# A change to a kernel

A Trainium2 kernel in Tile. Each change is traced through the code before it is run; then its result is given, and at the end why.

## The reference

~~~python
import jax, jax.numpy as jnp
from jax import lax
import numpy as np
D_MODEL = 1024
BATCH = 1
SEQ = 2048
DEPTH = 2
N_A_LAYERS = DEPTH // 2
N_B_LAYERS = DEPTH - N_A_LAYERS
CHUNK = 128
A_EXPAND = 2
A_WIDTH = A_EXPAND * D_MODEL
A_GROUPS = 16
A_GROUP_DIM = A_WIDTH // A_GROUPS
HEAD_DIM = 64
N_Q_HEADS = D_MODEL // HEAD_DIM
N_KV_HEADS = max(1, N_Q_HEADS // 8)
Q_PER_KV = N_Q_HEADS // N_KV_HEADS
B_WIDTH = N_Q_HEADS * HEAD_DIM
KV_WIDTH = N_KV_HEADS * HEAD_DIM
WINDOW = 128
ROPE_THETA = 10000.0
EPS = 1e-5
kernel_name = "yoco_gmlp_swa_sink_hybrid"
def rms_norm(x, g):
    xf = x.astype(jnp.float32)
    y = xf * lax.rsqrt(jnp.mean(xf * xf, axis=-1, keepdims=True) + EPS) * g.astype(jnp.float32)
    return y.astype(x.dtype)
def layer_norm(x, g, b):
    xf = x.astype(jnp.float32)
    mu = jnp.mean(xf, axis=-1, keepdims=True)
    xc = xf - mu
    var = jnp.mean(xc * xc, axis=-1, keepdims=True)
    y = xc * lax.rsqrt(var + EPS) * g.astype(jnp.float32) + b.astype(jnp.float32)
    return y.astype(x.dtype)
def rotary(x, pos):
    dh = x.shape[-1]
    inv_freq = ROPE_THETA ** (-jnp.arange(0, dh, 2, dtype=jnp.float32) / dh)
    ang = pos[:, None] * inv_freq[None, :]
    cos = jnp.cos(ang)[None, :, None, :].astype(x.dtype)
    sin = jnp.sin(ang)[None, :, None, :].astype(x.dtype)
    x1, x2 = jnp.split(x, 2, axis=-1)
    return jnp.concatenate([x1 * cos - x2 * sin, x2 * cos + x1 * sin], axis=-1)
def band(t):
    b, s, h, d = t.shape
    blk = t.reshape(b, s // CHUNK, CHUNK, h, d)
    prev = jnp.concatenate([jnp.zeros_like(blk[:, :1]), blk[:, :-1]], axis=1)
    return jnp.concatenate([prev, blk], axis=2)
def gmlp_mixer(h, w_in, ln_g, ln_b, ws, bs, w_out):
    b, s, _ = h.shape
    nc = s // CHUNK
    z = h @ w_in
    u, v, g = jnp.split(z, 3, axis=-1)
    v = layer_norm(v, ln_g, ln_b)
    v = v.reshape(b, nc, CHUNK, A_GROUPS, A_GROUP_DIM)
    causal = jnp.tril(jnp.ones((CHUNK, CHUNK), dtype=bool))
    wsm = jnp.where(causal[None], ws, jnp.zeros_like(ws)).astype(v.dtype)
    sv = jnp.einsum('gts,bcsgd->bctgd', wsm, v) + bs.T[:, :, None].astype(v.dtype)
    sv = sv.reshape(b, s, A_WIDTH)
    y = u * sv * jax.nn.silu(g)
    return y @ w_out
def swa_mixer(h, k_band, v_band, pos, w_in, b_q, sinks, w_out):
    b, s, _ = h.shape
    nb = s // CHUNK
    z = h @ w_in
    q, g = jnp.split(z, 2, axis=-1)
    q = (q + b_q).reshape(b, s, N_Q_HEADS, HEAD_DIM)
    q = rotary(q, pos).reshape(b, nb, CHUNK, N_KV_HEADS, Q_PER_KV, HEAD_DIM)
    scores = jnp.einsum('bnqhrd,bnkhd->bnhrqk', q, k_band).astype(jnp.float32) * (HEAD_DIM ** -0.5)
    qi = jnp.arange(CHUNK)[:, None]
    kj = jnp.arange(2 * CHUNK)[None, :]
    rel = kj - CHUNK - qi
    in_window = (rel <= 0) & (rel > -WINDOW)
    key_valid = (jnp.arange(nb)[:, None] * CHUNK + jnp.arange(2 * CHUNK)[None, :] - CHUNK) >= 0
    mask = in_window[None] & key_valid[:, None, :]
    scores = jnp.where(mask[None, :, None, None], scores, -jnp.inf)
    sink = sinks.astype(jnp.float32).reshape(N_KV_HEADS, Q_PER_KV)[None, None, :, :, None, None]
    m = jnp.maximum(jnp.max(scores, axis=-1, keepdims=True), sink)
    p = jnp.exp(scores - m)
    denom = jnp.sum(p, axis=-1, keepdims=True) + jnp.exp(sink - m)
    p = (p / denom).astype(v_band.dtype)
    o = jnp.einsum('bnhrqk,bnkhd->bnqhrd', p, v_band).reshape(b, s, B_WIDTH)
    y = o * jax.nn.silu(g)
    return y @ w_out
def setup_inputs(seed: int = 0) -> dict:
    key = jax.random.key(seed)
    ks = jax.random.split(key, 20)
    f32 = jnp.float32
    nrm = lambda k, shp, sc: jax.random.normal(k, shp, f32) * sc
    return {
        "x": nrm(ks[0], (BATCH, SEQ, D_MODEL), 1.0),
        "a_norm_g": 1.0 + nrm(ks[1], (N_A_LAYERS, D_MODEL), 0.02),
        "a_w_in": nrm(ks[2], (N_A_LAYERS, D_MODEL, 3 * A_WIDTH), D_MODEL ** -0.5),
        "a_ln_g": 1.0 + nrm(ks[3], (N_A_LAYERS, A_WIDTH), 0.02),
        "a_ln_b": nrm(ks[4], (N_A_LAYERS, A_WIDTH), 0.02),
        "a_ws": nrm(ks[5], (N_A_LAYERS, A_GROUPS, CHUNK, CHUNK), 0.5 * CHUNK ** -0.5),
        "a_bs": 1.0 + nrm(ks[6], (N_A_LAYERS, A_GROUPS, CHUNK), 0.02),
        "a_w_out": nrm(ks[7], (N_A_LAYERS, A_WIDTH, D_MODEL), 0.5 * A_WIDTH ** -0.5),
        "kv_norm_g": 1.0 + nrm(ks[8], (D_MODEL,), 0.02),
        "w_kv": nrm(ks[9], (D_MODEL, 2 * KV_WIDTH), D_MODEL ** -0.5),
        "b_kv": nrm(ks[10], (2 * KV_WIDTH,), 0.02),
        "b_norm_g": 1.0 + nrm(ks[11], (N_B_LAYERS, D_MODEL), 0.02),
        "b_w_in": nrm(ks[12], (N_B_LAYERS, D_MODEL, 2 * B_WIDTH), D_MODEL ** -0.5),
        "b_bq": nrm(ks[13], (N_B_LAYERS, B_WIDTH), 0.02),
        "b_sinks": nrm(ks[14], (N_B_LAYERS, N_Q_HEADS), 1.0),
        "b_w_out": nrm(ks[15], (N_B_LAYERS, B_WIDTH, D_MODEL), B_WIDTH ** -0.5),
        "final_norm_g": 1.0 + nrm(ks[16], (D_MODEL,), 0.02),
    }
def reference(x, a_norm_g, a_w_in, a_ln_g, a_ln_b, a_ws, a_bs, a_w_out, kv_norm_g, w_kv, b_kv,
              b_norm_g, b_w_in, b_bq, b_sinks, b_w_out, final_norm_g):
    b, s, _ = x.shape
    pos = jnp.arange(s, dtype=jnp.float32)
    h = x
    k_band = None
    v_band = None
    for l in range(DEPTH):
        if l < N_A_LAYERS:
            i = l
            h = h + gmlp_mixer(rms_norm(h, a_norm_g[i]), a_w_in[i], a_ln_g[i], a_ln_b[i],
                               a_ws[i], a_bs[i], a_w_out[i])
        else:
            if l == N_A_LAYERS:
                kv = rms_norm(h, kv_norm_g) @ w_kv + b_kv
                k, v = jnp.split(kv, 2, axis=-1)
                k = rotary(k.reshape(b, s, N_KV_HEADS, HEAD_DIM), pos)
                v = v.reshape(b, s, N_KV_HEADS, HEAD_DIM)
                k_band = band(k)
                v_band = band(v)
            i = l - N_A_LAYERS
            h = h + swa_mixer(rms_norm(h, b_norm_g[i]), k_band, v_band, pos,
                              b_w_in[i], b_bq[i], b_sinks[i], b_w_out[i])
    return rms_norm(h, final_norm_g)
_drawn_inputs = setup_inputs
def setup_inputs(seed=0):
    import zlib
    import numpy as np
    out = dict(_drawn_inputs(seed))
    spreads = {}
    factors = {'a_norm_g': 5.861,
     'a_ln_g': 8.0,
     'a_ln_b': 8.0,
     'a_bs': 8.0,
     'kv_norm_g': 8.0,
     'b_kv': 4.956,
     'b_norm_g': 8.0,
     'b_bq': 8.0,
     'b_sinks': 64.0,
     'final_norm_g': 8.179}
    for name, (base, spread) in spreads.items():
        noise = np.random.default_rng([zlib.crc32(name.encode()), seed]).standard_normal(out[name].shape)
        drawn = base * np.exp(spread * noise) if base else spread * noise
        out[name] = __import__('jax').numpy.asarray(drawn.astype(out[name].dtype))
    for name, factor in factors.items():
        out[name] = (out[name] * factor).astype(out[name].dtype)
    return out
~~~

## The kernel

This version passes the check below. Parts that the changes do not touch are left out, as marked.

~~~python
import heapq
from collections import deque
from contextlib import ExitStack
import numpy as np
import concourse.bass as bass
import concourse.tile as tile
from concourse import mybir
from concourse._compat import with_exitstack
from concourse.masks import make_identity
F32 = mybir.dt.float32
F32R = mybir.dt.float32r
I32 = mybir.dt.int32
AF = mybir.ActivationFunctionType
ALU = mybir.AluOpType
P = 128
S = 2048
D = 1024
KD = D // P
TB = 512
NB = S // TB
TT = TB // P
AW = 2048
NJ = AW // P
NQ = 4
HD = 64
RING = 6
EPS = 1e-5
SC = HD ** -0.5
NEG = -3.0e38
TH = 2
# ... lines 31 to 39 stand in the diff
RN2 = 5
TAIL1 = 3
TAIL2 = 4
TAIL_POOL = ()
GATE_ENG = 'V'
STEPS = ("11", "12", "s2", "s1", "s3", "s4", "22")
PLAIN = ("11", "12", "21", "22")
PIECES = "k00 k01 q00 q01 g00 q10 q11 g01 q20 q21 g10 q30 q31 g11 g20 g21 g30 g31".split()
ATT = [11, 12, 14, 15, 18, 20, 20, 22, 23, 26, 28, 28, 29, 31, 33, 35]
S_T = 4
# ... lines 50 to 54 left out
def trunk(ctx: ExitStack, tc: tile.TileContext, xT, wv, wug, wao, wkv, wqg, wbo, wsT, bs, gains, lngb,
          bq, bkv, sinks, rot, masks, out):
    nc = tc.nc
    V, A, G, PE = nc.vector, nc.scalar, nc.gpsimd, nc.tensor
    glob = ctx.enter_context(tc.tile_pool(name="glob", bufs=1))
    xcg = ctx.enter_context(tc.tile_pool(name="xcg", bufs=1))
    sm = ctx.enter_context(tc.tile_pool(name="sm", bufs=6))
    psum = ctx.enter_context(tc.tile_pool(name="psum", bufs=8, space=bass.MemoryType.PSUM))
    dram = ctx.enter_context(tc.tile_pool(name="dram", bufs=1, space=bass.MemoryType.DRAM))
    hD = [[dram.tile([P, TB], F32, name=f"h{b}_{k}", tag=f"h{b}_{k}") for k in range(KD)] for b in range(NB)]
    rD = [dram.tile([P, TB], F32, name=f"r{b}", tag=f"r{b}") for b in range(NB)]
    pD = [[dram.tile([P, TB], F32, name=f"p{b}_{k}", tag=f"p{b}_{k}") for k in range(KD)] for b in range(NB)]
# ... lines 67 to 74 stand in the diff
    gen = [None]
    def load(dst, src):
        nc.sync.dma_start(dst, src)
    def slot(dt=F32):
        return gen[0].tile([P, TB], dt, name="s", tag="s")
    def bank():
        return psum.tile([P, 512], F32, name="ps", tag="ps")
    ident = glob.tile([P, P], F32, name="ident")
    make_identity(nc, ident)
    ident_r = glob.tile([P, P], F32R, name="ident_r")
# ... lines 85 to 96 left out
    A.activation(warm, neghalf, AF.Square)
    g_sb = glob.tile([P, 4, KD], F32, name="g_sb")
    nc.sync.dma_start(g_sb, gains)
    a_g, kv_g, b_g, f_g = (g_sb[:, i, :] for i in range(4))
    def split(hi, lo, src, lo_eng=None):
        A.copy(hi, src)
        (lo_eng or V).tensor_tensor(lo, src, hi.bitcast(F32), ALU.subtract)
    def mm3(ps, ah, al, bh, bl, first, last):
        PE.matmul(ps, ah, bh, start=first, stop=False)
        PE.matmul(ps, ah, bl, start=False, stop=False)
        PE.matmul(ps, al, bh, start=False, stop=last)
# ... lines 108 to 111 left out
    now = [0]
    events = []
    def at(when, fn):
        heapq.heappush(events, (when, len(seq), fn))
        seq.append(0)
    seq = []
    def after(n, fn):
        at(now[0] + n, fn)
    def half():
# ... lines 121 to 138 stand in the diff
            if kind == "k" and j == 0:
                order += wkvD
            elif kind == "q" and j == 0:
                order += wqgD[2 * i:2 * i + 2]
            elif kind == "g":
                order.append(wqgD[8 + 2 * i + j])
        order += [wbo[i] for i in range(8)]
    ready = deque()
    wraw = [None]
    pos = [0]
    wtag = [0]
    def fetch():
        if pos[0] >= len(order):
# ... lines 152 to 163 stand in the diff
        wh, wl = w[:, :1024], w[:, 1024:]
        if src.shape[-1] == 2048:
            G.dma_start(w, src)
        else:
            raw = wraw[0].tile([P, 1024], F32, name="w_raw", bufs=W_RAW_BUFS)
# ... lines 169 to 174 stand in the diff
                break
            fetch()
        return ready.popleft()
    def sumsq_step(acc, src, eng=G):
        sq = slot()
        A.activation(sq, src, AF.Square)
        if acc is None:
            return sq
        eng.tensor_tensor(acc, acc, sq, ALU.add)
        return acc
    def by_token(mean, n):
        dg = slot()[:, :n * P].rearrange("p (c t) -> p c t", c=n)
        idb = ident[:, None, :].broadcast_to([P, n, P])
        V.tensor_tensor(dg, mean.rearrange("p (c t) -> p c t", c=n), idb, ALU.mult)
        m4 = sm.tile([P, n], F32, name="m4")
        V.tensor_reduce(m4, dg, mybir.AxisListType.X, ALU.add)
        V.tensor_scalar(m4, m4, EPS, None, ALU.add)
        r4 = sm.tile([P, n], F32, name="r4")
        G.tensor_tensor(r4, m4, neghalf.broadcast_to([P, n]), ALU.pow)
        return r4, dg, idb
    def rnorm(acc, done, wait=RN1, wait2=RN2, on_r4=None):
        ah, al = slot(F32R), slot(F32R)
        split(ah, al, acc, G)
        def first():
            ps = bank()
            PE.matmul(ps, inv_r, ah, start=True, stop=False)
            PE.matmul(ps, inv_r, al, start=False, stop=True)
            r4, _, idb = by_token(ps, TT)
            if on_r4:
                on_r4(r4)
            parts = []
            r4h = sm.tile([P, TT], F32R, name="r4h")
            V.tensor_copy(r4h, r4)
            r4l = sm.tile([P, TT], F32, name="r4l")
            V.tensor_tensor(r4l, r4, r4h.bitcast(F32), ALU.subtract)
            for z in (r4h.bitcast(F32), r4l):
                d = slot(F32R)
                V.tensor_tensor(d.rearrange("p (c t) -> p c t", c=TT), idb,
                                z[:, :, None].broadcast_to([P, TT, P]), ALU.mult)
                parts.append(d)
            def second():
                ps2 = bank()
                PE.matmul(ps2, ones_r, parts[0], start=True, stop=False)
                PE.matmul(ps2, ones_r, parts[1], start=False, stop=True)
                r = slot()
                A.copy(r, ps2)
                done(r)
            after(wait2, second)
        after(wait, first)
    def proj(xh, xl):
        wh, wl = weights()
        ps = bank()
        for k in range(KD):
            ks = slice(k * P, (k + 1) * P)
            mm3(ps, wh[:, ks], wl[:, ks], xh[k], xl[k], k == 0, k == KD - 1)
# ... lines 230 to 233 left out
    def hn_steps(b, hh, hl):
        box = []
        def step(k):
            if not hnt:
                hnt.extend(xcg.tile([P, 4 * TB], F32R, name="hn", tag=t) for t in ("11h", "11l", "12h", "12l"))
            if not box:
                r = slot()
                nc.sync.dma_start(r, rD[b])
                box.append(r)
            raw = slot()
            nc.sync.dma_start(raw, hD[b][k])
            V.tensor_tensor(raw, raw, box[0], ALU.mult)
            ks = slice((k % 4) * TB, (k % 4 + 1) * TB)
            h, l = (hnt[2 * (k // 4) + i][:, ks] for i in range(2))
            split(h, l, raw)
            hh.append(h)
            hl.append(l)
        return [lambda k=k: step(k) for k in range(KD)]
    with ExitStack() as actx:
        xca = actx.enter_context(tc.tile_pool(name="xca", bufs=1))
        ac = actx.enter_context(tc.tile_pool(name="ac", bufs=1))
        gen[0] = actx.enter_context(tc.tile_pool(name="gena", bufs=GEN_A))
        wraw[0] = actx.enter_context(tc.tile_pool(name="wra", bufs=1))
        lngb_sb = ac.tile([P, 2, NJ], F32, name="lngb_sb")
        ln_g, ln_b = lngb_sb[:, 0, :], lngb_sb[:, 1, :]
# ... lines 259 to 294 stand in the diff
            load(w3, wsT[:, 4 * q:4 * q + 4, :])
            load(c, bs[q * 512:(q + 1) * 512].partition_broadcast(P))
            def first():
                G.affine_select(out=w3, in_=w3, pattern=[[0, 4], [1, P]], base=0, channel_multiplier=-1,
                                compare_op=ALU.is_ge, fill=0.0)
            def second():
                ps = bank()
                PE.matmul(ps, ones, w, start=True, stop=True)
                for i in range(4):
                    ts, j = slice(i * P, (i + 1) * P), 4 * q + i
                    V.scalar_tensor_tensor(c[:, ts], ps[:, ts], ln_b[:, j:j + 1], c[:, ts], ALU.mult, ALU.add)
                    G.dma_start(wscD[j][:, :P], w[:, ts])
                    G.dma_start(wscD[j][:, P:], c[:, ts])
            after(2, first)
            after(5, second)
        def stat_steps(b):
            acc = [None]
            tiles = {}
            def fetch_x(k):
                tiles[k] = slot()
                load(tiles[k], xT[b, k])
            def step(k):
                acc[0] = sumsq_step(acc[0], tiles.pop(k), V)
# ... lines 318 to 352 stand in the diff
            G.tensor_tensor(a21, a11, a21, ALU.subtract)
            put(2, a21)
            G.tensor_tensor(a11, a22, a11, ALU.subtract)
            put(1, a11)
            G.tensor_tensor(a12, a12, a11, ALU.subtract)
            put(3, a12)
        pre_jobs = [(wkv[i], wkvD[i], kv_g[:, 4 * i:4 * i + 4], 4) for i in range(2)]
        pre_jobs += [(wqg[i], wqgD[i], b_g[:, 4 * (i % 2):4 * (i % 2) + 4], 4) for i in range(8)]
        pre_jobs += [(wqg[i], wqgD[i], b_g, 8) for i in range(8, 16)]
        def prescale(i):
            src, dst, g, nk = pre_jobs[i // 2]
            nk //= 2
            z = i % 2
            w = slot()
            load(w, src[:, z * 512:(z + 1) * 512])
# ... lines 368 to 374 stand in the diff
            product(a, "11", True)
            p1 = keep(a, 11)
            on_step(0)
            c = [bank() for _ in range(width)]
            product(c, "12", True)
            done(11, c, p1)
            on_step(1)
            product(a, "s2", False)
            u2 = keep(a, 12)
            on_step(2)
            c = [bank() for _ in range(width)]
            product(c, "s1", True)
            p5 = keep(c, 22)
            on_step(3)
            product(a, "s3", False)
            done(22, a, p5)
            on_step(4)
            product(c, "s4", False)
# ... lines 393 to 397 left out
        def copies(banks, quarter):
            out = []
            for ps in banks:
                t = slot()
                A.copy(t, ps)
                out.append(t)
            return out
        def by_columns(banks, n, first):
            xh, xl = X[n]
            for ps in banks:
                wh, wl = weights()
                for k in range(4):
                    cs, ts = slice(k * P, (k + 1) * P), slice(k * TB, (k + 1) * TB)
                    mm3c(ps, wh[:, cs], wl[:, cs], xh[:, ts], xl[:, ts], first and k == 0)
                half()
        def by_tokens(banks, n, first):
            xh, xl = X[n]
            for k in range(4):
                wh, wl = weights()
                for t, ps in enumerate(banks):
                    ts = slice(k * TB + t * P, k * TB + (t + 1) * P)
                    mm3c(ps, xh[:, ts], xl[:, ts], wh, wl, first and k == 0)
                half()
        def vphase(sb):
            st = [sm.tile([P, 4, 6], F32, name="bst", bufs=16) for _ in range(2 * TT)]
            for g in range(2):
                def done(quarter, banks, old):
                    col, ch = 2 * g + quarter // 10 - 1, TT * (quarter % 10 - 1)
                    for t, ps in enumerate(banks):
                        if old:
                            v = old[t]
                            V.tensor_tensor(v, ps, v, ALU.add)
                        else:
                            v = slot()
                            A.copy(v, ps)
                        V.bn_stats(st[ch + t][:, col, :], v)
                        G.dma_start(vD[sb][col][:, ch + t, :], v)
                chain_of(TT, by_tokens, copies, done, lambda s: None)
            return moments(st)
        def vphase_first():
            st = [sm.tile([P, 4, 6], F32, name="bst", bufs=16) for _ in range(2 * TT)]
            for c in range(4):
                for h in range(2):
                    banks = [bank() for _ in range(TT)]
                    for k in range(KD):
                        wh, wl = weights()
                        for t, ps in enumerate(banks):
                            ts = slice(t * P, (t + 1) * P)
                            mm3(ps, fx[h, k][0][:, ts], fx[h, k][1][:, ts], wh, wl, k == 0, k == KD - 1)
                        half()
                    for t, ps in enumerate(banks):
                        v = slot()
                        A.activation(v, ps, AF.Copy, scale=r4[h][:, t:t + 1])
                        A.dma_start(vD[0][c][:, TT * h + t, :], v)
                        V.bn_stats(st[TT * h + t][:, c, :], v)
            return moments(st)
        def moments(st):
            mv = sm.tile([P, 2 * TT, 2], F32, name="mv8", bufs=2)
            for t in range(2 * TT):
                V.bn_aggr(mv[:, t, :], st[t])
            rs = sm.tile([P, 2 * TT], F32, name="rs8", bufs=2)
            V.tensor_scalar(rs, mv[:, :, 1], EPS, None, ALU.add)
            G.tensor_tensor(rs, rs, neghalf.broadcast_to([P, 2 * TT]), ALU.pow)
            nb = sm.tile([P, 2 * TT], F32, name="nb8", bufs=2)
            V.scalar_tensor_tensor(nb, mv[:, :, 0], -1.0, rs, ALU.mult, ALU.mult)
            return nb, rs
        def load_v(sb, j):
            v = vtile().rearrange("p (c d) -> p c d", c=2 * TT)
            load(v, vD[sb][j // 4][:, :, (j % 4) * P:(j % 4 + 1) * P])
            wc = ac.tile([P, 256], F32, name="wc", bufs=3)
            load(wc, wscD[j])
            return v, wc
        def mix(j, ln, v, wc, us, sgs):
            nb, rs = ln
            for c in range(2 * TT):
                A.activation(v[:, c, :], v[:, c, :], AF.Identity, bias=nb[:, c:c + 1], scale=rs[:, c:c + 1])
            for h in range(2):
                psm = bank()
                for t in range(TT):
                    PE.matmul(psm[:, t * P:(t + 1) * P], v[:, h * TT + t, :], wc[:, :P], start=True, stop=True)
                sv = slot()
# ... lines 479 to 485 stand in the diff
            vs = []
            def done(quarter, banks, old):
                h = quarter % 10 - 1
                for i, ps in enumerate(banks):
                    if quarter == 21:
                        t = slot()
                        A.activation(t, ps, AF.Silu)
                    else:
                        t = old[i]
                        V.tensor_tensor(t, ps, t, ALU.add)
                        if quarter == 22:
                            A.activation(t, t, AF.Silu)
                    (us if quarter < 20 else sgs)[i][h] = t
            def on_step(s):
                if pend:
                    gate(pend, ln, s)
                if s == 4:
                    vs.extend(load_v(sb, j) for j in js)
                if s == 5 and ahead:
                    ahead()
                if next_set and s:
                    load_set(next_set, STEPS[s - 1])
                if next_set and s == 6:
                    load_set(next_set, STEPS[6])
            chain_of(2, by_columns, copies, done, on_step)
            return dict(js=js, us=us, sgs=sgs, vs=vs, key=(f"Y{kh}_", sb), jj=jj)
        def gate(pend, ln, s):
            if s < 2:
                mix(pend["js"][s], ln, *pend["vs"][s], pend["us"][s], pend["sgs"][s])
# ... lines 515 to 523 stand in the diff
                b, n = 2 * sb + quarter % 10 - 1, n + 4 * (quarter // 10 - 1)
                t = slot()
                load(t, pD[b][n] if kh else xT[b, n])
                out.append(t)
            return out
        def out_pair(sb, kh, m, acc, next_set, pend, ln, res, ahead):
            ns = (2 * m, 2 * m + 1)
            def keep(banks, quarter):
                out = res.pop(quarter)
                for ps, t in zip(banks, out):
                    V.tensor_tensor(t, ps, t, ALU.add)
                return out
            def done(quarter, banks, old):
                if old is None:
                    old = keep(banks, quarter)
                else:
                    for ps, t in zip(banks, old):
                        V.tensor_tensor(t, ps, t, ALU.add)
                for i, t in enumerate(old):
                    b, n = 2 * sb + quarter % 10 - 1, ns[i] + 4 * (quarter // 10 - 1)
                    if kh == 0:
                        G.dma_start(pD[b][n], t)
                    else:
                        G.dma_start(hD[b][n], t)
                        acc[b % 2] = sumsq_step(acc[b % 2], t)
            def on_step(s):
                if pend:
                    gate(pend, ln, s)
                if s in (0, 1, 4):
                    q = {0: 12, 1: 22, 4: 21}[s]
                    res[q] = res_loads(sb, kh, m, q)
                if s == 5 and ahead:
                    ahead()
                if next_set and s:
                    load_set(next_set, STEPS[s - 1])
# ... lines 559 to 565 stand in the diff
            quarter[q] = X[n]
        def first_x(h, k):
            t = slot()
            load(t, xT[h, k])
            return t
        def first_split(h, k, t):
            ks = slice((k % 4) * TB, (k % 4 + 1) * TB)
            hi, lo = (z[:, ks] for z in quarter[h, k // 4])
            A.activation(hi, t, AF.Copy, scale=a_g[:, k:k + 1])
            V.scalar_tensor_tensor(lo, t, a_g[:, k:k + 1], hi.bitcast(F32), ALU.mult, ALU.subtract)
            fx[h, k] = hi, lo
        box = [None, None]
# ... lines 578 to 584 stand in the diff
            if k in FIRST_W:
                fetch()
            first_split(0, k, xs[k])
        load(lngb_sb, lngb)
        for k in range(KD):
            after(ST0 + k // 2, lambda k=k: first_stat(0, k, xs[k], 1))
        ys = []
        for k in range(KD):
# ... lines 593 to 613 stand in the diff
                    after(3 + 3 * i // 2, lambda i=i: prescale(i))
                ln = vphase(sb)
            else:
# ... lines 617 to 625 stand in the diff
                res[11] = res_loads(sb, kh, m, 11)
            for kh in range(2):
                for jj in range(4):
# ... lines 629 to 640 stand in the diff
                    if m == 1:
                        nxt = ("Y1_", sb) if kh == 0 else ("X", 1) if sb == 0 else None
                    if sb and kh and m:
                        hn0 = ([], [])
                        for k, f in enumerate(hn_steps(0, *hn0)):
                            after(6 + k, f)
                    nx = 2 * kh + m + 1
                    out_pair(sb, kh, m, acc, nxt, pend, ln, res, (lambda: ahead(nx // 2, nx % 2)) if nx < 4 else None)
                    pend = None
            for h in range(2):
                rnorm(acc[h], lambda r, b=2 * sb + h: G.dma_start(rD[b], r))
    gen[0] = ctx.enter_context(tc.tile_pool(name="gen", bufs=GEN_B))
    bc = ctx.enter_context(tc.tile_pool(name="bc", bufs=1))
    qp = ctx.enter_context(tc.tile_pool(name="qp", bufs=2))
    wraw[0] = ctx.enter_context(tc.tile_pool(name="raw", bufs=W_RAW_BUFS))
# ... lines 656 to 667 left out
    def rope(src, nh, t0, nt, tab):
# ... lines 669 to 671 left out
        a, bb = slot()[:, :n], slot()[:, :n]
        av, bv = (z.rearrange("p (t h d) -> p t h d", t=nt, h=nh) for z in (a, bb))
        V.tensor_tensor(av, src, cs, ALU.mult)
        V.tensor_tensor(bv, src, sn, ALU.mult)
        a2, b2 = (z.rearrange("p (n f d) -> p n f d", f=2, d=32) for z in (a, bb))
        V.tensor_tensor(a2[:, :, 0, :], a2[:, :, 0, :], b2[:, :, 1, :], ALU.subtract)
        V.tensor_tensor(a2[:, :, 1, :], a2[:, :, 1, :], b2[:, :, 0, :], ALU.add)
        return a
    def natural(ps, t2, t, w2, hh, hl):
        for k in range(KD):
            wh, wl = w2[k // 4]
            ks = slice((k % 4) * 256, (k % 4 + 1) * 256)
            ts = slice(t * P, (t + 1) * P)
            mm3(ps[:, t2 * 256:(t2 + 1) * 256], hh[k][:, ts], hl[k][:, ts], wh[:, ks], wl[:, ks], k == 0, k == KD - 1)
        half()
    def kv_piece(b, tp, w2, hh, hl, tab):
        if not w2:
            w2.extend([weights(), weights()])
        ps = bank()
        for t2 in range(2):
            natural(ps, t2, 2 * tp + t2, w2, hh, hl)
        kvs = slot()
        kv3 = kvs.rearrange("p (t n) -> p t n", t=2)
        V.tensor_tensor(kv3, ps.rearrange("p (t n) -> p t n", t=2), bkv_sb[:, None, :].broadcast_to([P, 2, 256]),
                        ALU.add)
# ... lines 697 to 700 left out
        for t2 in range(2):
            sl = (c0 + t2) % RING
            ks = slot(F32R).rearrange("p (h s r d) -> p h s r d", h=2, s=2, r=2)
            src = kr[:, t2, :, None, :].broadcast_to([P, 2, 2, HD])
            A.copy(ks[:, :, 0], src)
            V.tensor_tensor(ks[:, :, 1], src, ks[:, :, 0].bitcast(F32), ALU.subtract)
            kss.append(ks)
            vsrc = kv3[:, t2, P:2 * P].rearrange("p (h d) -> p h d", h=2)
            A.copy(vst[:, sl, :, 0, :], vsrc)
            A.copy(vst[:, sl, :, 2, :], vsrc)
            V.tensor_tensor(vst[:, sl, :, 1, :], vsrc, vst[:, sl, :, 0, :].bitcast(F32), ALU.subtract)
        def turn():
            for t2 in range(2):
                sl = (c0 + t2) % RING
                pst = bank().bitcast(F32R)
                for i in range(4):
                    PE.transpose(pst[:, i * P:(i + 1) * P], kss[t2][:, i // 2, i % 2].rearrange("p r d -> p (r d)"),
                                 ident_r)
                A.copy(kst[:, :, :, sl, :], pst.bitcast(F32).rearrange("p (h s k) -> p h s k", h=2, s=2))
        after(K_T, turn)
    def q_piece(b, q, tp, w2, hh, hl, qT, tab):
        if not w2:
            w2.extend([weights(), weights()])
        ps = bank()
        for t2 in range(2):
            natural(ps, t2, 2 * tp + t2, w2, hh, hl)
        qs = slot()
# ... lines 728 to 732 left out
        for t2 in range(2):
# ... lines 734 to 748 left out
    def scores(b, q, t, qT):
# ... lines 750 to 758 left out
        for par in range(2):
# ... lines 760 to 766 left out
            s4 = ps.rearrange("p (i a k) -> p i a k", i=2, a=2)
# ... lines 768 to 786 left out
        rd = sm.tile([P, 4], F32, name="rd")
# ... lines 788 to 832 left out
    def outproj_b(b, yh, yl):
        hf, acc = [], [None]
        last = b + 1 == NB
# ... lines 836 to 864 left out
        ws = [weights() for _ in range(4)]
# ... lines 866 to 869 left out
        def tail_norm(hs):
            box = []
            def first():
                ps = bank()
                PE.matmul(ps[:, :256], inv_d, acc[0][:, hs], start=True, stop=True)
                r4, dg, idb = by_token(ps[:, :256], 2)
                V.tensor_tensor(dg, idb, r4[:, :, None].broadcast_to([P, 2, P]), ALU.mult)
                box.append(dg)
            def second():
                ps = bank()
                PE.matmul(ps[:, :256], ones, box[0], start=True, stop=True)
                r = slot()[:, :256]
                A.copy(r, ps[:, :256])
                box.append(r)
            def third():
                r = box[1]
                for n in range(KD):
                    eng = G if n in TAIL_POOL else V
# ... lines 888 to 890 left out
        for th in range(2):
# ... lines 892 to 905 left out
            first, second, third = tail_norm(hs)
# ... lines 907 to 915 left out
    for b in range(NB):
        tab = slot().rearrange("p (a t d) -> p a t d", a=2, t=TT)
        nc.sync.dma_start(tab, rot[b])
        hh, hl = hn0
        qT, yh, yl = {}, {}, {}
        os_, sgs = {}, {}
# ... lines 922 to 928 left out
        def attend(i, b=b, qT=qT, os_=os_, finish_quad=finish_quad):
# ... lines 930 to 933 left out
            def second():
                pT = turn_p(sp)
                def third():
                    values(q, t, pT, halves, os_[q])
                    if t == TT - 1:
                        finish_quad(q)
                after(T_PV, third)
# ... lines 941 to 947 left out
        for p in PIECES:
# ... lines 949 to 953 left out
            else:
                if j == 0:
                    sgs[i] = qp.tile([P, 2, TB], F32, name="sg")
# ... lines 957 to 962 left out
def _layout(i):
# ... lines 964 to 971 left out
    wv = w_in[:, AW:2 * AW].reshape(2, 4, P, 2, 2, 512)
# ... lines 973 to 1003 left out
def build(arrays):
    import concourse.bacc as _bacc
    nc = _bacc.Bacc("TRN2", target_bir_lowering=False, num_devices=1)
    args = [nc.dram_tensor(f"in_{n}", arrays[n].shape, F32, kind="ExternalInput").ap() for n in _INS]
    args.append(nc.dram_tensor("out_T", (D, S), F32, kind="ExternalOutput").ap())
# ... lines 1009 to 1017 left out
~~~

## The check

Each version is built for the chip and then run in the instruction-level simulator with its race detector on. The run must end, and the outputs must be finite and agree with the reference within bounds. A version can fail by a data race, a semaphore race, a deadlock, NaN or inf, wrong values, a read of memory that it has not written, or a refusal by the build. The simulator fills memory that was never written with NaN and refuses most reads of bytes that still belong to an earlier tile. Tile gives a tile its slot at its first write; tiles of one tag take their slots in the order in which the code first writes them, while other ready work may be reordered; a deadlock over slots is found when the kernel is built.

## Change 1, to the kernel above

~~~diff
--- before.py
+++ after.py
@@ -31,9 +31,9 @@
 W_RAW_BUFS = 2
 W_BUFS = 4
 LOOKAHEAD = 3
-GEN_A = 21
+GEN_A = 18
 GEN_B = 39
-RAW_A = 5
+RAW_A = 12
 ST0 = 1
 FIRST_W = (0, 2, 5)
 RN1 = 4
@@ -67,8 +67,8 @@
     rxD = [dram.tile([P, TB], F32, name=f"rx{b}", tag=f"rx{b}") for b in range(NB)]
     vD = [[dram.tile([P, 2 * TT, 512], F32, name=f"v{i}_{c}", tag=f"v{i}_{c}") for c in range(4)] for i in range(2)]
     wscD = [dram.tile([P, 256], F32, name=f"wsc{j}", tag=f"wsc{j}") for j in range(NJ)]
-    sumD = [[dram.tile([P, 2, 512], F32, name=f"su{i}_{n}", tag=f"su{i}_{n}") for n in range(4)] for i in range(16)]
-    setD = {(s, i): {n: dram.tile([P, 4, 2, TB], F32, name=f"{s}{i}_{n}", tag=f"{s}{i}_{n}") for n in STEPS}
+    sumD = [[dram.tile([P, 2, 512], F32, name=f"su{i}_{n}", tag=f"su{i}_{n}") for n in range(4)] for i in range(4)]
+    setD = {(s, i): {n: dram.tile([P, 4, TB], F32, name=f"{s}{i}_{n}", tag=f"{s}{i}_{n}") for n in STEPS}
             for s in ("X", "Y0_", "Y1_") for i in range(2)}
     wbD = [dram.tile([P, 2048], F32, name=f"wb{i}", tag=f"wb{i}") for i in range(18)]
     wkvD, wqgD = wbD[:2], wbD[2:]
@@ -121,18 +121,15 @@
         now[0] += 1
         while events and events[0][0] <= now[0]:
             heapq.heappop(events)[2]()
-    def piece(n, unit, quarters):
-        if n in PLAIN:
-            return quarters[PLAIN.index(n)]
-        return sumD[unit // 2][int(n[1]) - 1][:, unit % 2, :]
     order = []
     for i in range(2):
         if i == 0:
             order += [wv[c // 2, 2 * (c % 2) + k // 4, k % 4] for c in range(4) for _ in range(2) for k in range(KD)]
         else:
-            order += [piece(n, 24 + 4 * g + k, wv[g, :, k]) for g in range(2) for n in STEPS for k in range(4)]
-        order += [piece(n, j, wug[j]) for j0 in (0, 1, 2, 3, 8, 9, 10, 11) for n in STEPS for j in (j0, j0 + 4)]
-        order += [piece(n, 16 + j, wao[j]) for j0 in (0, 2, 4, 6) for n in STEPS for j in (j0, j0 + 1)]
+            order += [wv[g, PLAIN.index(n), k] if n in PLAIN else sumD[2 * g + k // 2][int(n[1]) - 1][:, k % 2, :]
+                      for g in range(2) for n in STEPS for k in range(4)]
+        order += [(n, wug, j) for j0 in (0, 1, 2, 3, 8, 9, 10, 11) for n in STEPS for j in (j0, j0 + 4)]
+        order += [(n, wao, j) for j0 in (0, 2, 4, 6) for n in STEPS for j in (j0, j0 + 1)]
     for b in range(NB):
         for p in PIECES:
             kind, i, j = p[0], int(p[1]), int(p[2])
@@ -152,12 +149,8 @@
             return
         src = order[pos[0]]
         pos[0] += 1
-        if src.shape[-1] == 512:
-            raw = wraw[0].tile([P, 512], F32, name="w_raw", bufs=RAW_A)
-            load(raw, src)
-            w = wraw[0].tile([P, 1024], F32R, name="wa", bufs=W_BUFS)
-            split(w[:, :512], w[:, 512:], raw)
-            ready.append((w[:, :512], w[:, 512:]))
+        if isinstance(src, tuple) or src.shape[-1] == 512:
+            ready.append(fetch_a(src))
             return
         w = xcg.tile([P, 2048], F32R, name="w", tag=("s2h", "s2l", "s1h", "s1l")[wtag[0] % 4])
         wtag[0] += 1
@@ -169,6 +162,39 @@
             load(raw, src)
             split(wh, wl, raw)
         ready.append((wh, wl))
+    units = {}
+    def fetch_a(src):
+        def rd(src):
+            t = wraw[0].tile([P, 512], F32, name="w_raw", bufs=RAW_A)
+            load(t, src)
+            return t
+        def split_a(raw):
+            w = wraw[0].tile([P, 1024], F32R, name="wa", bufs=W_BUFS)
+            split(w[:, :512], w[:, 512:], raw)
+            return w[:, :512], w[:, 512:]
+        if not isinstance(src, tuple):
+            return split_a(rd(src))
+        n, ws, j = src
+        q, key = ws[j], (id(ws), j)
+        u = units.setdefault(key, {})
+        if n == "11":
+            u["11"] = rd(q[0])
+            u["21"], u["22"] = rd(q[2]), rd(q[3])
+            return split_a(u["11"])
+        if n == "12":
+            u["12"] = rd(q[1])
+            w = split_a(u["12"])
+            G.tensor_tensor(u["22"], u["21"], u["22"], ALU.add)
+            G.tensor_tensor(u["21"], u["11"], u["21"], ALU.subtract)
+            G.tensor_tensor(u["11"], u["22"], u["11"], ALU.subtract)
+            G.tensor_tensor(u["12"], u["12"], u["11"], ALU.subtract)
+            return w
+        if n == "s3":
+            u["last"] = rd(q[3])
+        w = split_a(u.pop({"s2": "11", "s1": "22", "s3": "21", "s4": "12", "22": "last"}[n]))
+        if n == "22":
+            del units[key]
+        return w
     def weights():
         while len(ready) < LOOKAHEAD:
             if pos[0] >= len(order):
@@ -259,36 +285,39 @@
         X = {}
         def vtile(dt=F32):
             return ac.tile([P, 1024], dt, name="vp", bufs=2)
-        def hltile():
-            return ac.tile([P, 1024], F32R, name="hl", bufs=2)
         def new_set(n):
             pool = xca if n in ("s3", "s4", "22") else xcg
             X[n] = [pool.tile([P, 4 * TB], F32R, name="x" + z, tag=n + z) for z in "hl"]
         def load_set(key, n):
-            new_set(n)
-            for z in range(2):
-                G.dma_start(X[n][z].rearrange("p (k t) -> p k t", k=4), setD[key][n][:, :, z, :].bitcast(F32R))
-        def combos(q11, q12, q21, q22, eng):
-            yield q11
-            yield q21
-            t1 = slot()
-            eng.tensor_tensor(t1, q12, q11, ALU.subtract)
-            eng.tensor_tensor(q11, q22, t1, ALU.subtract)
-            yield q11
-            yield t1
-            eng.tensor_tensor(q12, q22, q12, ALU.subtract)
-            yield q12
-            yield q22
-            eng.tensor_tensor(q21, q21, q11, ALU.subtract)
-            yield q21
-        late = []
-        def put_dram(dst, t, eng=None):
-            while len(late) > 1:
-                late.pop(0)()
-            hl = hltile()
-            split(hl[:, :TB], hl[:, TB:], t, eng)
-            late.append(lambda: A.dma_start(dst, hl.rearrange("p (z t) -> p z t", z=2).bitcast(F32)))
-            after(1, lambda: late and late.pop(0)())
+            tiles = []
+            for k in range(4):
+                t = slot()
+                load(t, setD[key][n][:, k])
+                tiles.append(t)
+            def second():
+                new_set(n)
+                for k in range(4):
+                    ks = slice(k * TB, (k + 1) * TB)
+                    split(X[n][0][:, ks], X[n][1][:, ks], tiles[k])
+            after(1, second)
+        def combos(q11, q12, q21, q22, key, k):
+            put = lambda n, t: G.dma_start(setD[key][n][:, k], t)
+            put("11", q11)
+            put("12", q21)
+            put("s4", q22)
+            yield
+            t1, t2 = slot(), slot()
+            G.tensor_tensor(t1, q12, q11, ALU.subtract)
+            put("s1", t1)
+            G.tensor_tensor(t2, q22, t1, ALU.subtract)
+            put("s2", t2)
+            yield
+            t3, t4 = slot(), slot()
+            G.tensor_tensor(t3, q22, q12, ALU.subtract)
+            put("s3", t3)
+            G.tensor_tensor(t4, q21, t2, ALU.subtract)
+            put("22", t4)
+            yield
         def load_consts(q):
             w, c = slot(), slot()
             w3 = w.rearrange("p (j t) -> p j t", j=4)
@@ -318,35 +347,44 @@
                 if k == KD - 1:
                     rnorm(acc[0], lambda r: G.dma_start(rxD[b], r))
             return [lambda k=k: (k < KD and fetch_x(k), k > 1 and step(k - 2)) for k in range(KD + 2)]
-        def x_steps(sb, k):
-            gens, qs = [], []
+        def x_steps(sb, k, tag):
+            qs, its = [], []
             def begin():
-                for h in range(2):
-                    ts = [slot() for _ in range(3)]
-                    for t, src in zip(ts, (rxD[2 * sb + h], xT[2 * sb + h, k], xT[2 * sb + h, k + 4])):
-                        load(t, src)
-                    qs.append(ts)
-            def norm():
-                for r, x1, x2 in qs:
-                    for t, n in ((x1, k), (x2, k + 4)):
-                        V.scalar_tensor_tensor(t, t, a_g[:, n:n + 1], r, ALU.mult, ALU.mult)
-                gens.append(combos(qs[0][1], qs[1][1], qs[0][2], qs[1][2], V))
-            def step(n):
-                put_dram(setD["X", sb][n][:, k], next(gens[0]))
-            return [begin, lambda: None, norm] + [lambda n=n: step(n) for n in STEPS]
-        def sum_job(i, bufs):
-            src = wug[2 * i:2 * i + 2] if i < 8 else wao[2 * i - 16:2 * i - 14]
-            a11, a12, a21, a22 = bufs()
+                t = xcg.tile([P, 2048], F32, name="xq", tag=tag)
+                qs.extend(t[:, i * TB:(i + 1) * TB] for i in range(4))
+                if sb:
+                    for i, z in enumerate(qs):
+                        load(z, xT[2 + i // 2, k + 4 * (i % 2)])
+                    rs.extend(slot() for _ in range(2))
+                    for h in range(2):
+                        load(rs[h], rxD[2 + h])
+                else:
+                    rs.extend(r0[h] for h in range(2))
+            rs = []
+            def norm(i):
+                h, n = i // 2, k + 4 * (i % 2)
+                if sb:
+                    V.scalar_tensor_tensor(qs[i], qs[i], a_g[:, n:n + 1], rs[h], ALU.mult, ALU.mult)
+                else:
+                    hi, lo = fx[h, n]
+                    G.tensor_tensor(qs[i], hi.bitcast(F32), lo.bitcast(F32), ALU.add)
+                    V.tensor_tensor(qs[i], qs[i], rs[h], ALU.mult)
+            def norms(h):
+                norm(2 * h)
+                norm(2 * h + 1)
+            def step():
+                if not its:
+                    its.append(combos(qs[0], qs[2], qs[1], qs[3], ("X", sb), k))
+                next(its[0])
+            return [begin, lambda: None, lambda: norms(0), lambda: norms(1), step, step, step]
+        def sum_job(i):
+            t = [xcg.tile([P, 2048], F32, name="qa", tag=tag) for tag in ("11h", "11l")]
+            a11, a12, a21, a22 = (t[z // 2][:, (z % 2) * 1024:(z % 2 + 1) * 1024] for z in range(4))
             for t, q in ((a21, 2), (a22, 3), (a11, 0), (a12, 1)):
-                load(t.rearrange("p (u c) -> p u c", u=2), src[:, q].rearrange("u p c -> p u c"))
+                load(t.rearrange("p (u c) -> p u c", u=2),
+                     wv[i // 2, q, 2 * (i % 2):2 * (i % 2) + 2].rearrange("u p c -> p u c"))
             after(2, lambda: quarter_sums(a11, a12, a21, a22, lambda n, t: G.dma_start(
                 sumD[i][n], t.rearrange("p (u c) -> p u c", u=2))))
-        def v_sum_job(g, k):
-            a11, a12, a21, a22 = (slot() for _ in range(4))
-            for t, q in ((a21, 2), (a22, 3), (a11, 0), (a12, 1)):
-                load(t, wv[g, q, k])
-            after(2, lambda: quarter_sums(a11, a12, a21, a22, lambda n, t: G.dma_start(
-                sumD[12 + 2 * g + k // 2][n][:, k % 2, :], t)))
         def quarter_sums(a11, a12, a21, a22, put):
             G.tensor_tensor(a22, a21, a22, ALU.add)
             put(0, a22)
@@ -368,7 +406,14 @@
             def second():
                 w3 = w.rearrange("p (k n) -> p k n", k=nk)
                 G.tensor_tensor(w3, w3, g[:, z * nk:(z + 1) * nk, None].broadcast_to([P, nk, 512 // nk]), ALU.mult)
-                put_dram(dst.rearrange("p (s n) -> p s n", s=2)[:, :, z * 512:(z + 1) * 512], w, G)
+                for i, t in enumerate((slot(F32R), slot(F32R))):
+                    if i == 0:
+                        A.copy(t, w)
+                        hi = t
+                    else:
+                        G.tensor_tensor(t, w, hi.bitcast(F32), ALU.subtract)
+                for i, t in enumerate((hi, t)):
+                    G.dma_start(dst[:, i * 1024 + z * 512:i * 1024 + (z + 1) * 512], t.bitcast(F32))
             after(2, second)
         def chain_of(width, product, keep, done, on_step):
             a = [bank() for _ in range(width)]
@@ -479,7 +524,7 @@
                 V.scalar_tensor_tensor(sv.rearrange("p (c t) -> p c t", c=TT), psm.rearrange("p (c t) -> p c t", c=TT),
                                        ln_g[:, j:j + 1], wc[:, None, P:].broadcast_to([P, TT, P]), ALU.mult, ALU.add)
                 V.tensor_tensor(us[h], us[h], sv, ALU.mult)
-                G.tensor_tensor(us[h], us[h], sgs[h], ALU.mult)
+                V.tensor_tensor(us[h], us[h], sgs[h], ALU.mult)
         def ug_pair(sb, kh, jj, ln, pend, next_set, ahead):
             js = (8 * kh + jj, 8 * kh + jj + 4)
             us, sgs = [[None, None] for _ in js], [[None, None] for _ in js]
@@ -515,9 +560,9 @@
                 return
             if s == 2:
                 u = pend["us"]
-                pend["it"] = combos(u[0][0], u[0][1], u[1][0], u[1][1], G)
-            for n in STEPS[2 * s - 4:2 * s - 2]:
-                put_dram(setD[pend["key"]][n][:, pend["jj"]], next(pend["it"]))
+                pend["it"] = combos(u[0][0], u[0][1], u[1][0], u[1][1], pend["key"], pend["jj"])
+            if s < 5:
+                next(pend["it"])
         def res_loads(sb, kh, m, quarter):
             out = []
             for n in (2 * m, 2 * m + 1):
@@ -559,7 +604,7 @@
                 if next_set and s == 6:
                     load_set(next_set, STEPS[6])
             chain_of(2, by_columns, keep, done, on_step)
-        fx, r4 = {}, {}
+        fx, r4, r0 = {}, {}, {}
         quarter = {}
         for q, n in (((0, 0), "s1"), ((0, 1), "s3"), ((1, 0), "s4"), ((1, 1), "22")):
             new_set(n)
@@ -578,7 +623,7 @@
         def first_stat(h, k, t, wait):
             box[h] = sumsq_step(box[h], t, V)
             if k == KD - 1:
-                rnorm(box[h], lambda r: G.dma_start(rxD[h], r), wait, 4, lambda z: r4.update({h: z}))
+                rnorm(box[h], lambda r: r0.update({h: r}), wait, 4, lambda z: r4.update({h: z}))
         xs = []
         for k in range(KD):
             xs.append(first_x(0, k))
@@ -593,21 +638,20 @@
             after(1 + k // 2, lambda k=k: ys.append(first_x(1, k)))
             after(3 + k // 2, lambda k=k: first_split(1, k, ys[k]))
             after(6 + k // 2, lambda k=k: first_stat(1, k, ys[k], 2))
-        spare = [("11h", "11l"), ("12h", "12l"), ("s2h", "s2l")]
-        def spare_bufs():
-            tags = spare.pop(0)
-            spare.append(tags)
-            tiles = [xcg.tile([P, 2048], F32, name="qa", tag=t) for t in tags]
-            return [t[:, z * 1024:(z + 1) * 1024] for t in tiles for z in range(2)]
-        for i in range(12):
-            after(5 + 4 * i, lambda i=i: sum_job(i, spare_bufs))
+        for i in range(4):
+            after(6 + 6 * i, lambda i=i: sum_job(i))
         for k in range(4):
-            for i, f in enumerate(x_steps(0, k)):
-                after(18 + 9 * k + i, f)
+            for i, f in enumerate(x_steps(0, k, ("12h", "12l")[k % 2])):
+                after(18 + 6 * k + i, f)
+            for i, f in enumerate(x_steps(1, k, ("s2h", "s2l")[k % 2])):
+                after(38 + 6 * k + i, f)
+        for b in range(2, 4):
+            for i, f in enumerate(stat_steps(b)):
+                after(10 + 8 * (b - 2) + i, f)
         for q in range(4):
             after(14 + 4 * q, lambda q=q: load_consts(q))
-        for i, n in enumerate(("11", "12", "s2", "s1", "s3")):
-            after(57 + i, lambda n=n: load_set(("X", 0), n))
+        for i, n in ((50, "11"), (53, "12"), (58, "s1"), (60, "s3"), (62, "s2")):
+            after(i, lambda n=n: load_set(("X", 0), n))
         for sb in range(2):
             if sb:
                 for i in range(36):
@@ -617,9 +661,6 @@
                 ln = vphase_first()
                 load_set(("X", 0), "s4")
                 load_set(("X", 0), "22")
-                for b in range(2, 4):
-                    for i, f in enumerate(stat_steps(b)):
-                        after(8 + 48 * (b - 2) + 4 * i, f)
             pend = None
             res = {}
             def ahead(kh, m, sb=sb, res=res):
@@ -629,12 +670,6 @@
                     last = kh == 1 and jj == 3
                     pend = ug_pair(sb, kh, jj, ln, pend, ("Y0_", sb) if last else None, (lambda: ahead(0, 0)) if last else None)
             acc = [None, None]
-            if sb == 0:
-                for k in range(4):
-                    for i, f in enumerate(x_steps(1, k)):
-                        after(8 + 9 * k + i, f)
-                for i in range(8):
-                    after(3 + 5 * i, lambda i=i: v_sum_job(i // 4, i % 4))
             for kh in range(2):
                 for m in range(2):
                     nxt = None
~~~

### Trace

1. Hunks in order.
   - Constants: `GEN_A` 21 to 18 (tag `s`), `RAW_A` 5 to 12 (`w_raw`).
   - DRAM: `sumD` 16 to 4 entries, `setD` from `[P,4,2,TB]` to `[P,4,TB]`.
   - `order`: tuples `(n, wug, j)` and `(n, wao, j)`; `piece` removed.
   - `fetch` / `fetch_a` / `units`: weight sums formed in raw tiles.
   - `hltile` and `put_dram` removed; `load_set` loads four slots and splits one half later; `combos` writes DRAM itself.
   - `x_steps` uses `xcg` tags 12h/12l, s2h/s2l; `sum_job` uses 11h/11l; `v_sum_job` removed.
   - `prescale` splits into two slots; `mix` moves one multiply to VectorE; `gate` has three steps.
   - `r0` keeps two norms in slots; event times moved.

2. Space per partition. A slot is 512*4 = 2048 bytes. `gena` falls by 3*2048 = 6144. `w_raw` grows by 7*2048 = 14336. `hl` was 2 tiles of 1024*4, so 8192 is freed. 14336 - 6144 - 8192 = 0. The `xq` and `qa` tiles are 2048*4 = 8192 bytes, as large as the `[P, 4 * TB]` tiles of the same tags. No growth.

3. Weight formulas. `quarter_sums` gives s1 = 21+22, s3 = 11-21, s2 = s1-11, s4 = 12-s2. `fetch_a` at "12" writes `u["22"]`, `u["21"]`, `u["11"]`, `u["12"]` with the same four expressions in the same order. The pop map `"s2": "11", "s1": "22", "s3": "21", "s4": "12"` agrees. Quarter 22 itself is overwritten, but "s3" reads it again with `u["last"] = rd(q[3])`. The splits of "11" and "12" precede the in-place writes in code, and Tile tracks that write-after-read. `PLAIN` puts 11, 12, 21, 22 at 0..3, so `q[2]`, `q[3]` are right. `del units[key]` clears the entry before the second `i` repeats it.

4. Can 12 raw slots deadlock? A pair (j0, j0+4) takes 3+3 at "11", 1+1 at "12": 8 live. s2 and s1 release four; "s3" adds two. Ten tiles per pair, at most 8 live, and the next pair starts after "22" in `order`. Tile 12 takes a free slot, and the first `11` is dead since s2. Closed.

5. v sums. `sum_job(i)` covers g = i//2, k = 2*(i%2)+u and writes `sumD[i][n]` as `[P, u, c]`. The reader is `sumD[2 * g + k // 2][...][:, k % 2, :]`: the same element. All jobs end by half 6+18+2 = 26, long before `vphase(1)` fetches them.

6. Data sets. Old yields: 11 = q11, 12 = q21, s2 = q22-(q12-q11), s1 = q12-q11, s3 = q22-q12, s4 = q22, 22 = q21-s2. The new puts give exactly these, without overwriting the q tiles. `gate` calls `next` at s = 2, 3, 4, and `x_steps` calls step three times: all seven sets are written.

7. `x_steps` indices: `qs[i]` has h = i//2 and n = k + 4*(i%2). `combos(qs[0], qs[2], qs[1], qs[3])` is (h0,k), (h1,k), (h0,k+4), (h1,k+4), as formerly. For sb 0, hi+lo is x*a_g, then times r. Is `r0` there? `r0[1]`: `first_stat(1,7)` at half 9, +2, +4 = 15; `begin` runs at 18. For sb 1, `rxD[3]`: `stat_steps(3)` ends at 27, +4 +5 = 36; its first read is at 38. Both exist.

8. Tags in `xcg`. 11h/11l are free after 26, and `new_set("11")` comes at 51. `xq` on 12h/12l ends at 18+18+6 = 42; "12" is new at 54. `xq` on s2h/s2l ends at 56+6 = 62; s2 is new at 63. "s1" at 59 and "s3" at 61 replace the `fx[0,...]` tiles, last read by c=3, h=0, halves 49..56. "s4" and "22" are loaded after `vphase_first` and replaced at half 65, after the last `fx[1,...]` read. `setD["X",0]` is complete at 42, loaded from 50. No read of a missing tile.

9. Delay of `load_set`. In a chain, `on_step(s)` loads `STEPS[s-1]`, whose product is over; the replacement fires in a later product, and each product captures `xh, xl = X[n]` for its own n. The loads of "s4" and "22" at s = 6 land in the next product's first half, ahead of their use. The Y1 sets: the last pend (kh 1, jj 3) is gated in `out_pair(kh=0, m=0)`, and Y1 is loaded in m = 1. Ordered in code and tracked through DRAM tiles.

10. Are 18 slots enough? First writes follow code order, so as many slots as there are live tiles in code order are enough.
   - Start: 8 `xs`, falling while `ys` rises, plus acc and sq: about 11.
   - Half 23: r0 2, stat tiles and acc 3, ah/al 2, constants 4, t1/t2 2 = 13, briefly 14 with the x fetch and sq after t1 goes.
   - `ug_pair`, last, step 3: pend us 3, us 2, u2 2, p5 2, t2 1, load 4 = 14 (12 during `combos`).
   - Step 6 of that pair: us 4, sgs 4, `res[11]` 2 from `ahead`, then two `load_set` calls, 8: total 18.
   
   Eighteen equals the capacity. Does another slot come before a release? The next code is `out_pair` product "11": `weights()` takes no `s` tile, the banks are PSUM, and `half()` fires both `second` calls, releasing 8. The chain's tail is left out; if `done(21)` comes after `on_step(6)`, its two slots would bring 18 only after the loads: the sum is the same, 16 then 18.

11. Start of `vphase(1)`: load 8, acc 2, ah/al up to 4: at most 13, as the first acc is free after its split. In the chain: p1 or u2 plus p5, 8, prescale at most 2 w plus 2, rnorm parts 4 only in halves 4..9, when p1 alone is live. `out_pair` with pend, once the loads are released: 8+2, plus 1 for `sv` in `mix`. All below 18.

12. `prescale`: the tuple `(hi, t)` is evaluated with t as the low tile, and the destinations i*1024 + z*512 match `w[:, :1024], w[:, 1024:]`. GpSimdE operands here are SBUF only; the Trainium skill's PSUM page forbids it PSUM, and none of the new `G.tensor_tensor` lines reads a bank. `mix` on VectorE has SBUF operands.

13. `r4` tiles: `r4[0]` and `r4[1]` stay live through `vphase_first`, and two more rnorms now fall inside it: 4 of `bufs=6`. Every other `sm` tile is short-lived. PSUM: 4 banks in the loop plus event banks, of 8.

14. Weighing. Formulas, indices, writers and space all agree. The riskiest access is the double `load_set` at step 6, reaching 18 of 18 slots; `after(1, second)` firing at the next `half()` releases it before another `s` tile is needed. The forecast is a pass, with residual doubt on that exact fit.

Verdict before the run: it passes the check (chance of passing: 85 in 100).

### Result

The version passed the check. It also gave the right result on a Trainium2 chip.

## Why change 1 passed

A near version produced NaN or inf:

~~~text
NonfiniteError: rx3_140 has 65536 nan elements, 100%
~~~

From that version to this one:

~~~diff
--- before.py
+++ after.py
@@ -645,8 +645,8 @@
                 after(18 + 6 * k + i, f)
             for i, f in enumerate(x_steps(1, k, ("s2h", "s2l")[k % 2])):
-                after(36 + 6 * k + i, f)
+                after(38 + 6 * k + i, f)
         for b in range(2, 4):
             for i, f in enumerate(stat_steps(b)):
-                after(11 + 10 * (b - 2) + i, f)
+                after(10 + 8 * (b - 2) + i, f)
         for q in range(4):
             after(14 + 4 * q, lambda q=q: load_consts(q))
~~~

The change moves `stat_steps(b)` and `x_steps(1, k)` into the first v phase. The fragile link is `rxD[3]`: `begin` loads it with `load(rs[h], rxD[2 + h])`, and only the callback `lambda r: G.dma_start(rxD[b], r)` writes it. Event order settles which is issued first; a load issued earlier finds no write to depend on. That rule follows from the code's event queue and from Tile tracking dependencies in traced order; the check's NaN fill exposes the miss.

Here `stat_steps(3)` starts at 10 + 8 = 18 and ends at 27. `RN1 = 4` gives 31, `RN2 = 5` gives 36, and the first load is at 38: two halves of margin.

The near version started at 11 + 10 = 21, ended at 30 and wrote at 39, while `begin` ran at 36. Its message says every element of `rx3_140` was NaN, 65536 = 128 * 512, one whole `rxD` tile read before its write. `rxD[2]` was written there at 29, in time, which fits its absence from the message.

Both edits are needed by this count (neither alone was run). With 38 alone, 39 is late. With the statistics edit alone both fall at 36, and `begin`, pushed earlier, fires first by `len(seq)`.

The trace in hindsight. The forecast was right. Step 7 decided it: it counted `stat_steps(3)` to 27, added 4 and 5 for 36, and set that against the first read at 38, exactly the order the near version broke. One sentence of step 13 is false: not every other `sm` tile is short-lived, since the `bst` tiles live through a whole v phase and `nb8` and `rs8` until the last `mix` of their `sb`; they have their own `bufs` of 16 and 2, which the change leaves alone, so the forecast is not affected. Step 14 ranked the 18-of-18 slot fit as the riskiest place; the near run shows the `rxD[3]` margin as the one that did break. Step 10 rested partly on the left-out tail of `chain_of`, and the pass settles that the 18 slots build and run without a deadlock.

To carry over. When work is rescheduled onto numbered events, add the producer's chained `after` delays to its last step and compare with the consumer's first read of the same DRAM tile; on a tie, the event pushed earlier fires first.
